# A change to a kernel

A Trainium2 kernel in raw Bass. Each change is traced through the code before it is run; then its result is given, and at the end why.

## The inputs

From the reference program:

~~~python
D_MODEL = 2048
BATCH = 1
SEQ = 512
DEPTH = 1
CHUNK = 64
SSM_WIDTH = D_MODEL // 2
SSM_GROUP = 16
N_SSM_GROUPS = SSM_WIDTH // SSM_GROUP
SSM_STATE = 64
DT_MIN = 1e-3
DT_MAX = 1e-1
HEAD_DIM = 64
N_HEADS = (D_MODEL // 2) // HEAD_DIM
N_KV_HEADS = max(1, N_HEADS // 8)
Q_PER_KV = N_HEADS // N_KV_HEADS
ATTN_WIDTH = N_HEADS * HEAD_DIM
KV_WIDTH = N_KV_HEADS * HEAD_DIM
WINDOW = 128
WINDOW_CHUNKS = WINDOW // CHUNK
KEY_BLOCK = WINDOW_CHUNKS * CHUNK
D_FF = -(-8 * D_MODEL // (3 * 256)) * 256
OFF_U = 0
OFF_Q = OFF_U + SSM_WIDTH
OFF_K = OFF_Q + ATTN_WIDTH
OFF_V = OFF_K + KV_WIDTH
OFF_GA = OFF_V + KV_WIDTH
OFF_GB = OFF_GA + D_MODEL
IN_WIDTH = OFF_GB + D_MODEL
RMS_EPS = 1e-6
NEG_INF = -1e30
kernel_name = 'hybrid_s5_swa_sink_chunk_encoder'
_drawn_inputs = setup_inputs
def setup_inputs(seed: int = 0) -> dict:
    key = jax.random.key(seed)
    ks = jax.random.split(key, 24)
    f32 = jnp.float32
    def nrm(k, shape, scale):
        return jax.random.normal(k, shape, f32) * scale
    nl, g, p, c = DEPTH, N_SSM_GROUPS, SSM_STATE, SSM_GROUP
    n_idx = jnp.arange(p, dtype=f32)
    return {
        'x': nrm(ks[0], (BATCH, SEQ, D_MODEL), 1.0),
        'norm1_g': 1.0 + nrm(ks[1], (nl, D_MODEL), 0.01),
        'w_in': nrm(ks[2], (nl, D_MODEL, IN_WIDTH), D_MODEL ** -0.5),
        'lam_re': -0.5 + nrm(ks[3], (nl, g, p), 0.01),
        'lam_im': math.pi * n_idx + nrm(ks[4], (nl, g, p), 0.01),
        'log_dt': jax.random.uniform(ks[5], (nl, g), f32, math.log(DT_MIN), math.log(DT_MAX)),
        'b_re': nrm(ks[6], (nl, g, p, c), c ** -0.5),
        'b_im': nrm(ks[7], (nl, g, p, c), c ** -0.5),
        'c_re': nrm(ks[8], (nl, g, c, p), p ** -0.5),
        'c_im': nrm(ks[9], (nl, g, c, p), p ** -0.5),
        'd_skip': nrm(ks[10], (nl, g, c), 1.0),
        'w_glu': nrm(ks[11], (nl, SSM_WIDTH, SSM_WIDTH), SSM_WIDTH ** -0.5),
        'b_glu': nrm(ks[12], (nl, SSM_WIDTH), 0.01),
        'sinks': nrm(ks[13], (nl, N_HEADS), 1.0),
        'w_a': nrm(ks[14], (nl, SSM_WIDTH, D_MODEL), SSM_WIDTH ** -0.5),
        'w_b': nrm(ks[15], (nl, ATTN_WIDTH, D_MODEL), ATTN_WIDTH ** -0.5),
        'w_o': nrm(ks[16], (nl, D_MODEL, D_MODEL), D_MODEL ** -0.5),
        'norm2_g': 1.0 + nrm(ks[17], (nl, D_MODEL), 0.01),
        'w_gate': nrm(ks[18], (nl, D_MODEL, D_FF), D_MODEL ** -0.5),
        'w_up': nrm(ks[19], (nl, D_MODEL, D_FF), D_MODEL ** -0.5),
        'w_down': nrm(ks[20], (nl, D_FF, D_MODEL), D_FF ** -0.5),
        'normf_g': 1.0 + nrm(ks[21], (D_MODEL,), 0.01),
    }
def setup_inputs(seed=0):
    import zlib
    import numpy as np
    out = dict(_drawn_inputs(seed))
    spreads = {}
    factors = {'norm1_g': 8.0,
     'lam_re': 64.0,
     'b_re': 2.934,
     'b_im': 2.974,
     'c_re': 2.954,
     'c_im': 2.958,
     'b_glu': 60.434,
     'sinks': 3.484,
     'norm2_g': 31.38,
     'normf_g': 30.548}
    for name, (base, spread) in spreads.items():
        noise = np.random.default_rng([zlib.crc32(name.encode()), seed]).standard_normal(out[name].shape)
        drawn = base * np.exp(spread * noise) if base else spread * noise
        out[name] = __import__('jax').numpy.asarray(drawn.astype(out[name].dtype))
    for name, factor in factors.items():
        out[name] = (out[name] * factor).astype(out[name].dtype)
    return out
~~~

## The kernel

This version passes the check below. Parts that the changes do not touch are left out, as marked.

~~~python
import math
from contextlib import ExitStack
import numpy as np
import concourse.bass as bass
from concourse import mybir
F32 = mybir.dt.float32
F32R = mybir.dt.float32r
ACT = mybir.ActivationFunctionType
ALU = mybir.AluOpType
AX = mybir.AxisListType
P = 128
D = 2048
T = 512
TT = T // P
KT = D // P
HALF = 1024
HT = HALF // P
IN_W = 6400
OFF_Q, OFF_K, OFF_V, OFF_GATE = 1024, 2048, 2176, 2304
DFF = 5632
UNIT = KT * P
NG, GC, NS = 64, 16, 64
L = 8
M = T // L
GP = NG // 2
GB = 8
SCAN = 7
NBLK = GP // GB
NCH, CH = 8, 64
CH_Y, CH_Z = 2, 6
PAIRS, HD = 8, 64
KEYS = 128
FB, FT = 4, 11
DK = [4, 4, 3]
NB = D // 512
EPS = 1e-6
NEG = -1e30
GELU_C = math.sqrt(2.0 / math.pi)
ROUND = 1.5 * 2.0 ** 23
TWO_PI = [6.28125, 0.0019340515136718750, 1.2556659146e-6]
KPAD = 7 * GC + L * GC
U_KV = 16
U_GATE = 18
U_GLU = 50
U_AB = 54
U_O = 70
U_FF = 86
FB_UNITS = 2 * FT + NB * len(DK)
U_END = U_FF + FB * FB_UNITS
class Chain:
    def __init__(self, eng, sem):
        self.eng, self.sem, self.base, self.n, self.saved = eng, sem, 0, 0, []
    def count(self, ins):
        ins.then_inc(self.sem, 1)
        self.n += 1
    def __call__(self, ins):
        self.count(ins)
        self.eng.wait_ge(self.sem, self.base + self.n)
    def enter(self, j, per):
        self.saved.append(self.base + self.n)
        self.base, self.n = self.saved[-1] + j * per, 0
    def leave(self, times, per):
        assert self.n == per, (self.n, per)
        self.base, self.n = self.saved.pop() + times * per, 0
def build(nc, x, norm1_g, w_in, lam_re, lam_im, log_dt, b_re, b_im, c_re, c_im, d_skip, w_glu, b_glu,
# ... lines 66 to 68 left out
    with ctx:
        base = -(-nc.sbuf_base // 32) * 32
        end = nc.sbuf_usable_end
        def at(name, shape, kb, dt=F32):
            off = base + int(kb * 1024)
            assert off + 4 * int(np.prod(shape[1:])) <= end, name
            return nc.alloc_sbuf_tensor_at(name, shape, dt, offset=off)
        def sem(name):
            return ctx.enter_context(nc.semaphore(name))
# ... lines 78 to 84 left out
        b_half = at("b_half", [P, HT], 112.6875)
        stat = at("stat", [P, 4, TT], 112.71875)
        sink = at("sink", [P, PAIRS], 112.78125)
        sink_raw = at("sink_raw", [P, 2 * PAIRS], 112.9375)
        row_max = at("row_max", [P, PAIRS], 112.8125)
        neg_max = at("neg_max", [P, PAIRS], 112.84375)
        den = at("den", [P, PAIRS], 112.875)
        sink_e = at("sink_e", [P, PAIRS], 112.90625)
        vec_raw = at("vec_raw", [48, P], 113)
        ssq_p = at("ssq_p", [P, 2, TT], 113)
        a8 = at("a8", [P, 2, 2, GP], 113.5)
        A = 114
        xt = at("xt", [P, TT, D], A)
        x1 = at("x1", [P, TT, D], A)
        q_t = at("q_t", [P, PAIRS, T], A)
        cout = at("cout", [P, 2, GB, L + 1, GC], A + 16)
        tmp = at("tmp", [P, GB * (L + 1) * GC], A + 25)
        bb_pad = at("bb_pad", [P, 2, GB, 2 * GC], A + 29.5)
        k_pad = at("k_pad", [P, 2, CH + T], A + 16)
        v_t = at("v_t", [P, CH + T], A + 20.5)
        q_c = at("q_c", [P, PAIRS, CH], A + 22.75)
        k_c = at("k_c", [P, 2, KEYS], A + 24.75)
        v_ct = at("v_ct", [P, KEYS], A + 25.75)
        v_c = at("v_c", [P, P], A + 26.25)
        gate_o = at("gate_o", [P, 2, T], A + 27)
        state = at("state", [P, M, 2, GP], A + 32)
        b_sb = at("b_sb", [P, 2, GP, GC], A + 48)
        c_sb = at("c_sb", [P, 2, GP, GC], A + 52)
        powers = at("powers", [P, L + 1, 2, GP], A + 56)
        ab_f = at("ab_f", [P, 4, GP], A + 58.25)
        p_tmp = at("p_tmp", [P, 5, GP], A + 58.75)
        sc_w = at("sc_w", [P, SCAN + 1, 2, GP], A + 88)
        sc_t = at("sc_t", [P, 2, 2, GP], A + 90)
        sc_one = at("sc_one", [P, 1, 1, 1], A + 90.5)
        par = at("par", [GP, 4, 2, NS * GC], A + 60)
        lam = at("lam", [GP, 16, 2, NS], A + 32)
        dt_r = at("dt_r", [GP, 2], A + 92)
        bs_t = at("bs_t", [P, 2, GP, GC], A + 64)
        bin_t = at("bin_t", [P, 2, GB, P], A + 60)
        k_row = at("k_row", [GP, GB, KPAD], A + 68)
        u2 = at("u2", [P, 2 * GB, M], A + 76)
        u_p = at("u_p", [P, 2, L, M], A + 80)
        b_in = at("b_in", [P, 2, GB, L, GC], A + 84)
        bias = at("bias", [P, PAIRS, KEYS], A + 48)
        score = at("score", [P, PAIRS, KEYS], A + 52)
        prob = at("prob", [P, PAIRS, KEYS], A + 56)
        prob_t = at("prob_t", [P, PAIRS, P], A + 60)
        cy = at("cy", [P, 2, GB, P], A + 64)
        toe = at("toe", [P, 2 * GB, P], A + 72)
        u2y = at("u2y", [P, 2 * GB, M], A + 80)
        y_sb = at("y_sb", [P, 2, GB, M], A + 84)
        st_c = at("st_c", [P, 2, GB, M], A + 88)
        swap = y_sb[:, 0]
        yb_hi = at("yb_hi", [P, HT, T], A + 32, F32R)
        yb_lo = at("yb_lo", [P, HT, T], A + 48, F32R)
        ya_hi = at("ya_hi", [P, HT, T], A, F32R)
        ya_lo = at("ya_lo", [P, HT, T], A + 16, F32R)
        zz = at("zz", [P, HT, T], A + 64)
        y_in = at("y_in", [P, 2, T], A + 80)
        u_in = at("u_in", [P, 2, T], A + 84)
        g_v = at("g_v", [P, 2, T], A + 88)
        gate_in = at("gate_in", [P, 2, 2, T], A + 80)
        mrg = at("mrg", [P, 2, T], A + 88)
        xn = at("xn", [P, TT, D], A + 32)
        m_hi = at("m_hi", [P, FT, T], A + 32, F32R)
        m_lo = at("m_lo", [P, FT, T], A + 54, F32R)
        ff_t = at("ff_t", [P, T], A + 76)
        ff_m = at("ff_m", [P, T], A + 78)
        normf = at("normf", [P, D], A + 84)
        xg = at("xg", [P, TT, D], 48)
        bank = [ctx.enter_context(nc.psum_tensor(f"bank{i}", [P, 512], F32)) for i in range(8)]
        raw_here = [sem("raw_here0"), sem("raw_here1")]
        hi_ready = sem("hi_ready")
        lo_ready = sem("lo_ready")
        units_done = sem("units_done")
# ... lines 160 to 163 left out
        dve_own, pool_own = sem("dve_own"), sem("pool_own")
        ssq_ready, var_ready = sem("ssq_ready"), sem("var_ready")
        root_ready, rstd_ready = sem("root_ready"), sem("rstd_ready")
        xa_ready = sem("xa_ready")
        xn_ready = sem("xn_ready")
        tr_done = sem("tr_done")
        nhi_ready, nlo_ready = sem("nhi_ready"), sem("nlo_ready")
        par_t, par_out = sem("par_t"), sem("par_out")
        dt_exp, mag_arg, mag_ready = sem("dt_exp"), sem("mag_arg"), sem("mag_ready")
        ang_ready, sin_ready, af_ready = sem("ang_ready"), sem("sin_ready"), sem("af_ready")
        vec_ready = sem("vec_ready")
# ... lines 175 to 203 left out
        def k_rows(w):
            return w[0].rearrange("(k p) n -> p k n", p=P)
# ... lines 206 to 209 left out
        def slot(tile, p, width):
            return tile[:, p, :].rearrange("p (k n) -> p k n", n=width)
        def arrived(q, p):
            return 16 * q + 16
        block = ctx.enter_context(nc.Block())
        def apart(eng):
            eng.wait_ge(vec_ready, 1)
        @block.sync
        def _(sp):
            for i, v in enumerate((lam_re, lam_im)):
                sp.dma_start(lam[:, i], v[0].rearrange("(h g) p -> g h p", h=2)).then_inc(dt_here, 16)
            with nc.allow_non_contiguous_dma(reason="64 step sizes"):
                sp.dma_start(dt_r[:, :], log_dt[0].rearrange("(h g) -> g h", h=2)).then_inc(dt_here, 16)
            for t in range(TT):
                sp.dma_start(xt[:, t, :], x_v[:, t, :]).then_inc(x_here[t], 16)
            def load(u, p, src, dst, first=False):
                if not first:
                    sp.wait_ge(lo_ready, u - 1)
                sp.dma_start(dst, src).then_inc(raw_here[p], 16)
            def load_in(b, first=False):
                cols = [b * P, b * P + NBLK * P, b * (2 * P) + OFF_Q, b * (2 * P) + (OFF_Q + P)]
                for i, c in enumerate(cols):
                    load(4 * b + i, i % 2, win_v[:, :, bass.ds(c, P)], slot(raw, i % 2, P), first=first and i < 2)
# ... lines 233 to 287 left out
        def _(pool):
# ... lines 289 to 301 left out
            def times(dst, n, xs, ys):
                def part(x0, r):
                    return powers[:, x0:x0 + n, r, :]
                def one(r):
                    return powers[:, ys:ys + 1, r, :].to_broadcast([P, n, GP])
                t = p_tmp[:, 0:n, :]
                own(v.tensor_tensor(t, part(xs, 1), one(1), ALU.mult))
                own(v.tensor_tensor(part(dst, 0), part(xs, 0), one(0), ALU.mult))
                own(v.tensor_tensor(part(dst, 0), part(dst, 0), t, ALU.subtract))
                own(v.tensor_tensor(t, part(xs, 1), one(0), ALU.mult))
                own(v.tensor_tensor(part(dst, 1), part(xs, 0), one(1), ALU.mult))
                own(v.tensor_tensor(part(dst, 1), part(dst, 1), t, ALU.add))
            times(2, 1, 1, 1)
            times(3, 2, 1, 2)
# ... lines 316 to 330 left out
            own(v.tensor_tensor(b_sb[:, 0], b_sb[:, 0], t1, ALU.subtract))
            v.tensor_tensor(b_sb[:, 1], b_sb[:, 1], t0, ALU.add).then_inc(b_scaled, 1)
            pool.memset(k_row[:, :, 0:7 * GC], 0.0).then_inc(krow_zero, 1)
            with pool.Fori(0, NBLK) as b:
# ... lines 335 to 354 left out
            def copy(dst, src):
                shape = [P] + [int(n) for n in dst.shape[1:]]
                return pool.tensor_tensor(dst, src, sc_one[:, :, :, :].to_broadcast(shape), ALU.mult)
            own(pool.memset(sc_one[:, :, :, :], 1.0))
            own(copy(sc_w[:, 0:1], state[:, 0:1]))
            with pool.Fori(0, (M - 1) // SCAN) as m:
# ... lines 361 to 363 left out
                for i in range(SCAN):
                    prev, cur = sc_w[:, i], sc_w[:, i + 1]
                    own(pool.tensor_tensor(sc_t[:, :], prev.unsqueeze(1).to_broadcast([P, 2, 2, GP]), a8[:, :],
                                           ALU.mult))
                    own(pool.tensor_tensor(cur, cur, sc_t[:, 0], ALU.add))
                    own(pool.tensor_tensor(cur, cur, sc_t[:, 1, ::-1, :], ALU.add))
                own.count(copy(sc_w[:, 0:1], sc_w[:, SCAN:]))
                own(copy(state[:, bass.ds(m * SCAN + 1, SCAN)], sc_w[:, 1:]))
# ... lines 372 to 379 left out
                        pool.tensor_copy((st_c[rows, h] if r == h else swap[rows])[:, :, 1:M],
                                         state[rows, 0:M - 1, r, bass.ds(b * GB, GB)].rearrange("p m g -> p g m")
                                         ).then_inc(st_staged, 1)
                pool.wait_ge(y_stored, 128 * b + 128)
            pool.wait_ge(zz_ready, HT)
            for i in range(2):
                pool.wait_ge(gate_st[i], 16 * 16)
            for i in range(2):
                for e in range(2):
                    pool.dma_start(gate_in[:, i, e, :], gate_s[16 * e + i]).then_inc(gin_here[i], 16)
            with pool.Fori(1, 8) as j:
                for i in range(2):
                    pool.wait_ge(mrg_ready, 2 * j + i - 1)
                    apart(pool)
                    for e in range(2):
                        pool.dma_start(gate_in[:, i, e, :], gate_s[2 * j + (16 * e + i)]).then_inc(gin_here[i], 16)
            for t in range(TT):
                pool.wait_ge(units_done, 2 + U_O + t)
                pool.dma_start(x1[:, t, :], x_v[:, t, :]).then_inc(xres_here, 16)
            pool.wait_ge(mlo_ready, KT)
            pool.dma_start(normf[:, :], normf_g.partition_broadcast(P)).then_inc(normf_here, 16)
            pool.wait_ge(normf_here, 16)
            for n in range(NB):
                cols = slice(512 * n, 512 * n + 512)
                for t in range(TT):
                    pool.wait_ge(tok_free, 4 + NB * TT * FB + TT * n + t + 1)
                    pool.tensor_tensor(xg[:, t, cols], x1[:, t, cols], normf[:, cols], ALU.mult
                                       ).then_inc(by_g_ready, 1)
        @block.scalar
        def _(act):
            run = nc.scalar.activation
            def hi(q, p, here, n=UNIT):
                act.wait_ge(raw_here[p], here)
                act.wait_ge(units_done, 2 * q + (p + 1))
                run(w_hi[:, p, 0:n], raw[:, p, 0:n], ACT.Copy).then_inc(hi_ready, 1)
            def unit_done(q, p):
                act.wait_ge(units_done, 2 * q + (p + 3))
            def square(src, t, cols, scratch, sums):
                run(scratch, src[:, t, cols], ACT.Square, accum_out=sums[:, t:t + 1]).then_inc(ssq_ready, 1)
            def early_squares(c, src, scratch):
                for t in range(TT):
                    act.wait_ge(tok_free, 4 + NB * TT * (FB if c == 2 else 0) + TT * (NB - 2) + t + 1)
                    square(src, t, slice(0, D - 512), scratch[:, t, 0:D - 512], ssq_p[:, 0])
            def norm_tile(c, t, dst, done):
                act.wait_ge(var_ready, TT * c + t + 1)
                run(stat[:, 2, t:t + 1], stat[:, 1, t:t + 1], ACT.Sqrt).then_inc(root_ready, 1)
                act.wait_ge(rstd_ready, TT * c + t + 1)
                src = x1 if c == 1 else dst
                run(dst[:, t, HALF:], src[:, t, HALF:], ACT.Copy, scale=stat[:, 3, t:t + 1]).then_inc(done, 1)
            def transposed(c, g0, q, here):
                for k in range(KT):
                    act.wait_ge(tr_done, c * KT + k + 1)
                    run(act_hi[:, k, :], bank[1 + k % 7][:, :], ACT.Copy, scale=vec_t[:, g0 + k:g0 + k + 1]
                        ).then_inc(nhi_ready, 1)
                    if k == KT // 2:
                        hi(q, 1, here)
            scratch = act_lo[:, :, :].rearrange("p (t k) n -> p t (k n)", t=TT)
            act.dma_start(ident[:, :], ident_c[:, :]).then_inc(ident_here, 16)
            for r0, v, n in ((0, norm1_g[0], KT), (16, norm2_g[0], KT),
                             (32, d_skip[0].rearrange("g c -> (g c)"), HT), (40, b_glu[0], HT)):
                act.dma_start(vec_raw[r0:r0 + n, :], v.rearrange("(k p) -> k p", p=P)).then_inc(const_here, 16)
            act.dma_start(sink_raw[:, :], sinks[0].partition_broadcast(P)).then_inc(const_here, 16)
            act.wait_ge(dt_here, 48)
            run(dt_r[:, :], dt_r[:, :], ACT.Exp).then_inc(dt_exp, 1)
            act.wait_ge(mag_arg, 1)
            run(lam[:, 2], lam[:, 2], ACT.Exp).then_inc(mag_ready, 1)
            act.wait_ge(ang_ready, 1)
            run(lam[:, 5], lam[:, 4], ACT.Sin, scale=0.5)
            run(lam[:, 6], lam[:, 4], ACT.Sin).then_inc(sin_ready, 1)
            for t in range(TT):
                act.wait_ge(x_here[t], 16)
                square(xt, t, slice(0, D), scratch[:, t], stat[:, 0])
            act.wait_ge(var_ready, TT)
            run(stat[:, 2, :], stat[:, 1, :], ACT.Sqrt).then_inc(root_ready, TT)
            act.wait_ge(rstd_ready, TT)
            for t in (2, 3):
                run(xt[:, t, HALF:], xt[:, t, HALF:], ACT.Copy, scale=stat[:, 3, t:t + 1]).then_inc(xn_ready, 1)
            hi(0, 0, arrived(0, 0))
            act.wait_ge(vec_ready, 1)
            run(b_half[:, :], vec_t[:, 40:48], ACT.Copy, scale=0.5).then_inc(read_out, 2)
            transposed(0, 0, 0, arrived(0, 1))
            def mixer_inputs(b, first):
                def step(i):
                    if not (first and i == 0):
                        hi(2 * b + (i + 1) // 2, (i + 1) % 2, arrived(2 * b + (i + 1) // 2, 0))
                    unit_done(2 * b + i // 2, i % 2)
                for i in range(2):
                    step(i)
                    if first and i == 0:
                        for e in (2, 3, 0, 1):
                            act.wait_ge(par_t, 2 + (e + 2) % 4)
                            run((b_sb if e < 2 else c_sb)[:, e % 2].rearrange("p g c -> p c g"),
                                bank[2 + e][:, :].rearrange("p (c g) -> p c g", g=GP), ACT.Copy).then_inc(par_out, 1)
                    run(u_p[:, i].rearrange("p s m -> p m s"), bank[i][:, :].rearrange("p (m s) -> p m s", s=L),
                        ACT.Copy).then_inc(read_out, 1)
                step(2)
                run(q_t[:, 2 * b, :], bank[0][:, :], ACT.Copy).then_inc(read_out, 1)
                for e in range(4):
                    act.wait_ge(bint_done, 4 * b + (e + 1))
                    run(bin_t[:, e // 2, 4 * (e % 2):4 * (e % 2) + 4, :],
                        bank[2 + e][:, :].rearrange("p (g w) -> p g w", w=P), ACT.Copy).then_inc(bint_ready, 1)
                act.wait_ge(k_done, b + 1)
                if first:
                    act.wait_ge(krow_zero, 1)
                else:
                    act.wait_ge(tab_stored, 48 * b)
                for e in range(2):
# ... lines 487 to 505 left out
            act.dma_start(k_pad[0:64, 1, CH:], k_pad[64:P, 1, CH:]).then_inc(kv_dup, 16)
            act.dma_start(bias[:, :, :], alibi_c[:, :, :]).then_inc(bias_here, 16)
            hi(9, 0, arrived(9, 0))
            unit_done(8, 1)
            run(v_t[:, CH:], bank[1][:, :], ACT.Copy).then_inc(read_out, 1)
            def load_y(t):
                h, b = t // NBLK, t % NBLK
                if t == 0:
                    act.wait_ge(y_stored, 16 * L * NBLK)
                elif t >= 2:
                    act.wait_ge(zz_ready, t - 1)
                for dst, src in ((y_in, y_s), (u_in, u_s)):
                    act.dma_start(dst[:, t % 2, :], src[b, h * P:(h + 1) * P].rearrange("c t m -> c (t m)")
                                  ).then_inc(yin_here[t % 2], 16)
            def z_hi(tiles):
                for n in tiles:
                    act.wait_ge(zz_ready, n + 1)
                    run(act_hi[:, n, :], zz[:, n, :], ACT.Copy, scale=0.5).then_inc(zhi_ready, 1)
            def gates(n, first=False, y=None, z=None):
                q0 = 2 * n + U_GATE // 2
                def gate(i):
# ... lines 527 to 542 left out
                    if not (first and i < 2):
                        act.wait_ge(gate_st[i % 2], 32 * n + 16 * (i // 2))
                    run(gate_o[:, i % 2, :], bank[i % 2][:, :], ACT.Tanh, scale=0.5).then_inc(read_out, 1)
                    act.wait_ge(read_out, 4 * n + (U_GATE + i + 3))
                    act.dma_start(gate_s[4 * n + i], gate_o[:, i % 2, :]).then_inc(gate_st[i % 2], 16)
                    if z is not None:
                        act.wait_ge(y_arg, z + i + 1)
                        run(g_v[:, i % 2, :], g_v[:, i % 2, :], ACT.Tanh, scale=GELU_C).then_inc(y_tanh, 1)
                gate(0)
                act.wait_ge(scores_done, n + 1)
                run(v_c[:, :], bank[6][:, 0:P], ACT.Copy).then_inc(vc_ready, 1)
                act.wait_ge(neg_ready, n + 1)
                for j in range(PAIRS):
                    run(prob[:, j, :], score[:, j, :], ACT.Exp, bias=neg_max[:, j:j + 1], accum_out=den[:, j:j + 1])
                run(sink_e[:, :], sink_e[:, :], ACT.Exp).then_inc(exps, 1)
                gate(1)
# ... lines 559 to 564 left out
            def y_part(b, h):
                act.wait_ge(y_done, 2 * b + (h + 1))
                run(y_sb[:, h], bank[7][:, :].rearrange("p (g m) -> p g m", m=M), ACT.Copy).then_inc(y_ev, 1)
                if h == 1:
                    act.wait_ge(y_ev, 2 * b + 2)
                    for t in range(L):
                        act.dma_start(y_s[b, :, t, :].rearrange("(j c) m -> c j m", c=GC),
                                      y_sb[16 * t:16 * t + 16].rearrange("p h g m -> p (h g) m")
                                      ).then_inc(y_stored, 16)
# ... lines 574 to 587 left out
            for i in range(4):
# ... lines 589 to 592 left out
                for e in range(2):
                    n = 2 * i + e
                    if i > 0:
                        act.wait_ge(yalo_ready, n - 1)
                    run(g_v[:, e, :], bank[2 * e + i % 2][:, :], ACT.Tanh, scale=0.5, bias=b_half[:, n:n + 1]
                        ).then_inc(read_out if e else glu_t, 1)
                for e in range(2):
                    n = 2 * i + e
                    act.wait_ge(glu_m, n + 1)
                    run(ya_hi[:, n, :], g_v[:, e, :], ACT.Copy, scale=0.25).then_inc(yahi_ready, 1)
            def merge(j, last=False):
                q = U_AB // 2 + j
                for i in range(2):
                    if i == 0:
                        hi(q, 1, 32 * j + (arrived(U_AB // 2, 1) + 16))
                    elif last:
                        hi(q + 1, 0, arrived(q + 1, 0) + 128)
                    else:
                        hi(q + 1, 0, 32 * j + (arrived(U_AB // 2, 0) + 48))
                    act.wait_ge(mrg_ready, 2 * j + (i + 1))
                    run(act_hi[:, 2 * j + i, :], mrg[:, i, :], ACT.Copy, scale=0.5).then_inc(mhi_ready, 1)
            with act.Fori(0, 7) as j:
                merge(j)
            merge(7, last=True)
            def here(q):
                return 16 * q + (16 + 128)
            def out_block(n, last=False):
                for i in range(4):
                    q = 2 * n + (U_O + i + 1) // 2
                    hi(q, (i + 1) % 2, here(q))
                    if last and i == 2:
                        early_squares(1, x1, xn)
# ... lines 625 to 627 left out
            for t in range(TT):
                act.wait_ge(tok_free, 4 + (NB - 1) * TT + t + 1)
                square(x1, t, slice(D - 512, D), xn[:, t, D - 512:], ssq_p[:, 1])
                norm_tile(1, t, xn, xn_ready)
            transposed(1, KT, U_FF // 2, here(U_FF // 2))
            def ff_block(f, first=False, last=False):
                q0 = f * (FB_UNITS // 2) + U_FF // 2
                def tiles(j, first=False):
                    if not first:
                        hi(q0 + j, 1, here(q0 + j))
                    unit_done(q0 + j, 0)
                    run(ff_t[:, :], bank[0][:, :], ACT.Tanh, scale=0.5).then_inc(ff_tanh, 1)
                    hi(q0 + j + 1, 0, here(q0 + j + 1))
                    act.wait_ge(up_read, f * FT + j + 2)
                    run(m_hi[:, j, :], ff_m[:, :], ACT.Copy, scale=0.5).then_inc(ffhi_ready, 1)
                if first:
                    tiles(0, first=True)
                with act.Fori(1 if first else 0, FT) as j:
                    tiles(j)
                def down(n, very_last=False):
                    for u in range(6):
                        if not (very_last and u == 5):
                            q = q0 + FT + 3 * n + (u + 1) // 2
                            full = u % 3 != 1
                            hi(q, (u + 1) % 2, here(q), UNIT if full else DK[2] * 512)
                        if very_last and u == 2:
                            early_squares(2, x1, scratch)
                if last:
                    down(0)
                    down(1, True)
                else:
                    with act.Fori(0, 2) as n:
                        down(n)
            ff_block(0, first=True)
            with act.Fori(1, FB - 1) as f:
                ff_block(f)
            ff_block(FB - 1, last=True)
            for t in range(TT):
                act.wait_ge(tok_free, 4 + NB * TT * (FB + 1) - TT + t + 1)
                square(x1, t, slice(D - 512, D), scratch[:, t, D - 512:], ssq_p[:, 1])
                norm_tile(2, t, xg, out_ready)
                act.wait_ge(out_ready, 2 * t + 2)
                act.dma_start(out_v[:, t, :], xg[:, t, :]).then_inc(out_st, 16)
        @block.vector
        def _(dve):
            v = nc.vector
            own = Chain(dve, dve_own)
            def lo(u, p, n=UNIT):
                dve.wait_ge(hi_ready, u + 1)
                v.tensor_tensor(w_lo[:, p, 0:n], raw[:, p, 0:n], w_hi[:, p, 0:n].bitcast(F32), ALU.subtract
                                ).then_inc(lo_ready, 1)
            def transposed(c, g0, u):
                for k in range(KT):
                    dve.wait_ge(nhi_ready, c * KT + k + 1)
                    v.scalar_tensor_tensor(act_lo[:, k, :], bank[1 + k % 7][:, :], vec_t[:, g0 + k:g0 + k + 1],
                                           act_hi[:, k, :].bitcast(F32), ALU.mult, ALU.subtract
                                           ).then_inc(nlo_ready, 1)
                    if k == KT // 2:
                        lo(u, 1)
            def norm_tile(c, t, dst, done):
                dve.wait_ge(ssq_ready, TT * 2 * c + t + 1)
                own(v.tensor_tensor(stat[:, 0, t:t + 1], ssq_p[:, 0, t:t + 1], ssq_p[:, 1, t:t + 1], ALU.add))
                v.tensor_scalar(stat[:, 1, t:t + 1], stat[:, 0, t:t + 1], 1.0 / D, EPS, ALU.mult, ALU.add
                                ).then_inc(var_ready, 1)
                dve.wait_ge(root_ready, TT * c + t + 1)
                if c == 2:
                    dve.wait_ge(by_g_ready, NB * TT - TT + t + 1)
                v.reciprocal(stat[:, 3, t:t + 1], stat[:, 2, t:t + 1]).then_inc(rstd_ready, 1)
                dve.wait_ge(rstd_ready, TT * c + t + 1)
                src = x1 if c == 1 else dst
                v.tensor_scalar(dst[:, t, 0:HALF], src[:, t, 0:HALF], stat[:, 3, t:t + 1], None, ALU.mult
                                ).then_inc(done, 1)
            dve.wait_ge(dt_here, 48)
            dve.wait_ge(dt_exp, 1)
            for h in range(2):
                v.tensor_scalar(lam[:, 3, h], lam[:, 1, h], dt_r[:, h:h + 1], None, ALU.mult)
            for h in range(2):
                ins = v.tensor_scalar(lam[:, 2, h], lam[:, 0, h], dt_r[:, h:h + 1], None, ALU.mult)
            ins.then_inc(mag_arg, 1)
            dve.wait_ge(mag_arg, 1)
            own(v.tensor_scalar(lam[:, 4], lam[:, 3], 1.0 / (2.0 * math.pi), ROUND, ALU.mult, ALU.add))
            own(v.tensor_scalar(lam[:, 7], lam[:, 4], -ROUND, None, ALU.add))
            for part in TWO_PI:
                own(v.scalar_tensor_tensor(lam[:, 3], lam[:, 7], -part, lam[:, 3], ALU.mult, ALU.add))
            v.tensor_scalar(lam[:, 4], lam[:, 3], 3.1415925, -3.1415925, ALU.min, ALU.max).then_inc(ang_ready, 1)
            dve.wait_ge(sin_ready, 1)
            dve.wait_ge(mag_ready, 1)
            own(v.tensor_tensor(lam[:, 7], lam[:, 5], lam[:, 5], ALU.mult))
            own(v.tensor_scalar(lam[:, 7], lam[:, 7], -2.0, 1.0, ALU.mult, ALU.add))
            own(v.tensor_tensor(lam[:, 8], lam[:, 2], lam[:, 7], ALU.mult))
            own(v.tensor_tensor(lam[:, 9], lam[:, 2], lam[:, 6], ALU.mult))
            own(v.tensor_scalar(lam[:, 3], lam[:, 8], -1.0, None, ALU.add))
            own(v.tensor_tensor(lam[:, 4], lam[:, 0], lam[:, 0], ALU.mult))
            own(v.tensor_tensor(lam[:, 5], lam[:, 1], lam[:, 1], ALU.mult))
            own(v.tensor_tensor(lam[:, 4], lam[:, 4], lam[:, 5], ALU.add))
            own(v.reciprocal(lam[:, 12], lam[:, 4]))
            for out_, (i0, i1), (i2, i3), op in ((10, (3, 0), (9, 1), ALU.add), (11, (9, 0), (3, 1), ALU.subtract)):
                own(v.tensor_tensor(lam[:, 5], lam[:, i0], lam[:, i1], ALU.mult))
                own(v.tensor_tensor(lam[:, 6], lam[:, i2], lam[:, i3], ALU.mult))
                own(v.tensor_tensor(lam[:, 7], lam[:, 5], lam[:, 6], op))
                ins = v.tensor_tensor(lam[:, out_], lam[:, 7], lam[:, 12], ALU.mult)
                if out_ == 10:
                    own(ins)
# ... lines 731 to 736 left out
            for e in range(2):
                v.tensor_copy(sink[64 * e:64 * e + 64, :], sink_raw[64 * e:64 * e + 64, e::2])
            dve.wait_ge(ssq_ready, TT)
            v.tensor_scalar(stat[:, 1, :], stat[:, 0, :], 1.0 / D, EPS, ALU.mult, ALU.add).then_inc(var_ready, TT)
            dve.wait_ge(root_ready, TT)
            v.reciprocal(stat[:, 3, :], stat[:, 2, :]).then_inc(rstd_ready, TT)
            dve.wait_ge(rstd_ready, TT)
            for t in range(TT):
                v.tensor_scalar(xt[:, t, 0:HALF], xt[:, t, 0:HALF], stat[:, 3, t:t + 1], None, ALU.mult
                                ).then_inc(xa_ready, 1)
            for t in (0, 1):
                v.tensor_scalar(xt[:, t, HALF:], xt[:, t, HALF:], stat[:, 3, t:t + 1], None, ALU.mult
                                ).then_inc(xn_ready, 1)
            lo(0, 0)
# ... lines 751 to 753 left out
            def tables(b, first):
                def blk(tile, r):
                    return tile[:, r, bass.ds(b * GB, GB), :]
                def pw(r, l0, n):
                    return powers[:, l0:l0 + n, r, bass.ds(b * GB, GB)].rearrange("p l g -> p g l")
                def product(out_, a, ar, pr, n, l0):
                    shape = [P, GB, n, GC]
                    return v.tensor_tensor(out_, blk(a, ar).unsqueeze(2).to_broadcast(shape),
                                           pw(pr, l0, n).unsqueeze(3).to_broadcast(shape), ALU.mult)
                if not first:
                    lo(4 * b + 1, 1)
# ... lines 765 to 793 left out
                own(product(b_in[:, 1], b_sb, 0, 1, L, 0))
                v.tensor_tensor(b_in[:, 1], b_in[:, 1], bt, ALU.add).then_inc(tab_b, 1)
                lo(4 * b + 3, 1)
                lo(4 * b + 4, 0)
# ... lines 798 to 811 left out
            def gelu_arg(t):
                i = t % 2
                dve.wait_ge(yin_here[i], 32 * (t // 2 + 1))
                own(v.scalar_tensor_tensor(y_in[:, i, :], u_in[:, i, :], vec_t[:, 32 + t:33 + t], y_in[:, i, :],
                                           ALU.mult, ALU.add))
                own(v.tensor_tensor(g_v[:, i, :], y_in[:, i, :], y_in[:, i, :], ALU.mult))
                own(v.tensor_scalar(g_v[:, i, :], g_v[:, i, :], 0.044715, 1.0, ALU.mult, ALU.add))
                v.tensor_tensor(g_v[:, i, :], g_v[:, i, :], y_in[:, i, :], ALU.mult).then_inc(y_arg, 1)
            def gelu(t):
                i = t % 2
                dve.wait_ge(y_tanh, t + 1)
                v.scalar_tensor_tensor(zz[:, t, :].rearrange("p (m t) -> p t m", t=L),
                                       g_v[:, i, :].rearrange("p (t m) -> p t m", t=L), 1.0,
                                       y_in[:, i, :].rearrange("p (t m) -> p t m", t=L), ALU.add, ALU.mult
                                       ).then_inc(zz_ready, 1)
            def z_lo(tiles):
                for n in tiles:
                    dve.wait_ge(zhi_ready, n + 1)
                    v.scalar_tensor_tensor(act_lo[:, n, :], zz[:, n, :], 0.5, act_hi[:, n, :].bitcast(F32),
                                           ALU.mult, ALU.subtract).then_inc(zlo_ready, 1)
            def attend(n, first=False, z=None):
                u0 = 4 * n + U_GATE
                def lo_gelu(i):
                    lo(u0 + i + 1, (i + 1) % 2)
                    if z is not None:
                        if i > 0:
                            gelu(z + i - 1)
                        gelu_arg(z + i)
# ... lines 840 to 844 left out
                for e in range(2):
                    own(v.tensor_tensor(score[:, 4 * e:4 * e + 4, :],
                                        bank[2 + e][:, :].rearrange("p (j w) -> p j w", w=KEYS),
                                        bias[:, 4 * e:4 * e + 4, :], ALU.add))
                if first:
                    own(v.memset(score[:, :, 0:CH], NEG))
# ... lines 851 to 855 left out
                dve.wait_ge(exps, n + 1)
                own(v.tensor_tensor(den[:, :], den[:, :], sink_e[:, :], ALU.add))
                own(v.reciprocal(den[:, :], den[:, :]))
                v.tensor_tensor(prob[:, :, :], prob[:, :, :], den[:, :].unsqueeze(2).to_broadcast([P, PAIRS, KEYS]),
# ... lines 860 to 885 left out
            for i in range(4):
# ... lines 887 to 889 left out
                for e in range(2):
# ... lines 891 to 893 left out
                    else:
                        dve.wait_ge(read_out, u + 3)
                    v.scalar_tensor_tensor(g_v[:, e, :], g_v[:, e, :], 1.0, zz[:, n, :], ALU.add, ALU.mult
                                           ).then_inc(glu_m, 1)
                for e in range(2):
                    n = 2 * i + e
                    dve.wait_ge(yahi_ready, n + 1)
                    v.scalar_tensor_tensor(ya_lo[:, n, :], g_v[:, e, :], 0.25, ya_hi[:, n, :].bitcast(F32),
                                           ALU.mult, ALU.subtract).then_inc(yalo_ready, 1)
            v.memset(stat[:, 2, :], 0.0).then_inc(tok_free, TT)
            with dve.Fori(0, 8) as j:
                own.enter(j, 2)
                for i in range(2):
                    u = 2 * j + (U_AB + i)
                    lo(u + 1, (i + 1) % 2)
                    dve.wait_ge(gin_here[i], 32 * j + 32)
                    dve.wait_ge(units_done, u + 3)
                    own(v.scalar_tensor_tensor(mrg[:, i, :], gate_in[:, i, 0, :], 1.0, bank[i][:, :],
                                               ALU.add, ALU.mult))
                    v.scalar_tensor_tensor(gate_in[:, i, 1, :], gate_in[:, i, 1, :], 1.0, bank[2 + i][:, :],
                                           ALU.add, ALU.mult).then_inc(read_out, 1)
                    dve.wait_ge(read_out, u + 3)
                    v.tensor_tensor(mrg[:, i, :], mrg[:, i, :], gate_in[:, i, 1, :], ALU.add).then_inc(mrg_ready, 1)
                    dve.wait_ge(mhi_ready, 2 * j + (i + 1))
                    v.scalar_tensor_tensor(act_lo[:, 2 * j + i, :], mrg[:, i, :], 0.5,
                                           act_hi[:, 2 * j + i, :].bitcast(F32), ALU.mult, ALU.subtract
                                           ).then_inc(mlo_ready, 1)
                own.leave(8, 2)
            def add_tile(t, n, w, done):
                if t < TT - 1:
                    dve.wait_ge(tok_done, 3 * done + (t + 1))
                else:
                    dve.wait_ge(units_done, w)
                cols = bass.ds(n * 512, 512)
                v.tensor_tensor(x1[:, t, cols], x1[:, t, cols], bank[4 + t][:, :], ALU.add).then_inc(tok_free, 1)
            def add_up(n, w, done):
                for t in range(TT):
                    add_tile(t, n, w, done)
            def out_split(n):
                for i in range(4):
                    lo(4 * n + (U_O + i + 1), (i + 1) % 2)
            with dve.Fori(0, NB - 1) as n:
                out_split(n)
                dve.wait_ge(xres_here, 16 * TT)
                add_up(n, 4 * n + (U_O + 4 + 2), n)
            n = NB - 1
            out_split(n)
            for t in range(TT):
                add_tile(t, n, 4 * n + U_O + 4 + 2, n)
                norm_tile(1, t, xn, xa_ready)
            transposed(1, KT, U_FF + 1)
            v.memset(stat[:, 0, :], 0.0).then_inc(ff_read, 1)
            v.memset(stat[:, 1, :], 0.0).then_inc(up_read, 1)
            def ff_block(f, first=False, last=False):
                u0 = f * FB_UNITS + U_FF
                def tiles(j, first=False):
                    t = f * FT + j
                    if not first:
                        lo(2 * j + u0 + 1, 1)
                    dve.wait_ge(ff_tanh, t + 1)
                    v.scalar_tensor_tensor(ff_m[:, :], ff_t[:, :], 1.0, bank[0][:, :], ALU.add, ALU.mult
                                           ).then_inc(ff_read, 1)
                    lo(2 * j + u0 + 2, 0)
                    dve.wait_ge(units_done, 2 * j + u0 + 4)
                    dve.wait_ge(ff_read, t + 2)
                    v.tensor_tensor(ff_m[:, :], ff_m[:, :], bank[1][:, :], ALU.mult).then_inc(up_read, 1)
                    dve.wait_ge(up_read, t + 2)
                    dve.wait_ge(ffhi_ready, t + 1)
                    v.scalar_tensor_tensor(m_lo[:, j, :], ff_m[:, :], 0.5, m_hi[:, j, :].bitcast(F32),
                                           ALU.mult, ALU.subtract).then_inc(fflo_ready, 1)
                    dve.wait_ge(fflo_ready, t + 1)
                if first:
                    tiles(0, first=True)
                with dve.Fori(1 if first else 0, FT) as j:
                    tiles(j)
                def down(n, very_last=False):
                    for i in range(2):
                        for e in range(3):
                            x_ = 3 * i + e
                            if not (very_last and x_ == 5):
                                lo(6 * n + (x_ + 1) + u0 + 2 * FT, (x_ + 1) % 2, DK[2] * 512 if e == 1 else UNIT)
                        c = 2 * n + i
                        w, done = 6 * n + (3 * i + 3 + 2) + u0 + 2 * FT, f * NB + 2 * n + (i + NB)
                        if very_last and i == 1:
                            for t in range(TT):
                                add_tile(t, c, w, done)
                                norm_tile(2, t, xg, out_ready)
                        else:
                            add_up(c, w, done)
                if last:
                    down(0)
                    down(1, True)
                else:
                    with dve.Fori(0, 2) as n:
                        down(n)
            ff_block(0, first=True)
            with dve.Fori(1, FB - 1) as f:
                ff_block(f)
            ff_block(FB - 1, last=True)
        @block.tensor
        def _(pe):
            mm = nc.tensor.matmul
            def three(out_, a_hi, a_lo, b_hi, b_lo, first, last):
                mm(out_, a_hi, b_hi, start=first, stop=False)
                mm(out_, a_hi, b_lo, start=False, stop=False)
                return mm(out_, a_lo, b_hi, start=False, stop=last)
            def unit_here(u):
                pe.wait_ge(lo_ready, u + 1)
            def tile_unit(u, p, out_, between=None):
                unit_here(u)
                for k in range(KT):
                    if between is not None:
                        between(k)
                    ins = three(out_, slot(w_hi, p, P)[:, k], slot(w_lo, p, P)[:, k], act_hi[:, k], act_lo[:, k],
                                k == 0, k == KT - 1)
                ins.then_inc(units_done, 1)
            def in_unit(u, p, between=None):
                pe.wait_ge(read_out, u + 1)
                tile_unit(u, p, bank[p][:, :], between)
            def transpose(src, t, k):
                return nc.tensor.transpose(bank[1 + k % 7][:, t * P:(t + 1) * P], src[:, t, k * P:(k + 1) * P],
                                           ident[:, :])
# ... lines 1016 to 1040 left out
            for i in range(4):
                ins = nc.tensor.transpose(bank[0][:, i * GP:(i + 1) * GP],
                                          lam[:, 8 + i].rearrange("g h p -> g (h p)"), ident[0:GP, 0:GP])
            ins.then_inc(par_t, 1)
            pe.wait_ge(const_here, 80)
# ... lines 1046 to 1178 left out
            def ff_tiles(f, j, first=False):
                u0 = f * FB_UNITS + U_FF
                if not first:
                    pe.wait_ge(ff_read, f * FT + j + 1)
                    tile_unit(2 * j + u0, 0, bank[0][:, :])
                pe.wait_ge(up_read, f * FT + j + 1)
                tile_unit(2 * j + u0 + 1, 1, bank[1][:, :])
            def ff_down(f):
                u0 = f * FB_UNITS + U_FF
                with pe.Fori(0, 2) as n:
                    for i in range(2):
                        for e in range(3):
                            x_ = 3 * i + e
                            pe.wait_ge(fflo_ready, f * FT + min(4 * e + 4, FT))
                            tok_unit(6 * n + x_ + u0 + 2 * FT, x_ % 2, 4 * e, DK[e], m_hi, m_lo, e == 0, e == 2,
                                     TT * NB + f * (TT * NB) + n * (2 * TT) + i * TT)
            ff_tiles(0, 0, first=True)
# ... lines 1196 to 1202 left out
_INS = ["x", "norm1_g", "w_in", "lam_re", "lam_im", "log_dt", "b_re", "b_im", "c_re", "c_im", "d_skip", "w_glu",
        "b_glu", "sinks", "w_a", "w_b", "w_o", "norm2_g", "w_gate", "w_up", "w_down", "normf_g"]
def alibi():
    dist = np.abs(np.arange(CH)[:, None] + (KEYS - CH) - np.arange(KEYS)[None, :]).astype(np.float32)
    heads = 2 * PAIRS
    slopes = (2.0 ** (-8.0 * np.arange(1, heads + 1) / heads)).astype(np.float32)
    b = -(slopes.reshape(PAIRS, 2)[:, :, None, None] * dist)
    return np.ascontiguousarray(b.transpose(1, 2, 0, 3).reshape(P, PAIRS, KEYS), dtype=np.float32)
def kernel(**inputs):
# ... lines 1212 to 1217 left out
    args = [nc.dram_tensor(n, a.shape, F32, kind="ExternalInput").ap() for n, a in arrays.items()]
    for n, shape in (("u_s", (NBLK, 2 * P, L, M)), ("cout_s", (NBLK, P, 2, GB, P)),
                     ("kp_s", (NBLK, GC, 2, GB, KPAD)), ("y_s", (NBLK, 2 * P, L, M)), ("gate_s", (32, P, T))):
        args.append(nc.dram_tensor(n, shape, F32).ap())
    args.append(nc.dram_tensor("out", (1, T, D), F32, kind="ExternalOutput").ap())
# ... lines 1223 to 1226 left out
~~~

## The check

Each version is built for the chip and then run in the instruction-level simulator with its race detector on. The run must end, and the outputs must be finite and agree with the reference within bounds. A version can fail by a data race, a semaphore race, a deadlock, NaN or inf, wrong values, a read of memory that it has not written, or a refusal by the build. The simulator fills memory that was never written with NaN and refuses most reads of bytes that still belong to an earlier tile.

## Change 1, to the kernel above

~~~diff
--- before.py
+++ after.py
@@ -119,6 +119,7 @@
         par = at("par", [GP, 4, 2, NS * GC], A + 60)
         lam = at("lam", [GP, 16, 2, NS], A + 32)
         dt_r = at("dt_r", [GP, 2], A + 92)
+        root_t = at("root_t", [P, 1], A + 93)
         bs_t = at("bs_t", [P, 2, GP, GC], A + 64)
         bin_t = at("bin_t", [P, 2, GB, P], A + 60)
         k_row = at("k_row", [GP, GB, KPAD], A + 68)
@@ -414,15 +415,20 @@
                 run(w_hi[:, p, 0:n], raw[:, p, 0:n], ACT.Copy).then_inc(hi_ready, 1)
             def unit_done(q, p):
                 act.wait_ge(units_done, 2 * q + (p + 3))
+            def root_table(x_):
+                run(root_t[0:x_.shape[0], :], x_, ACT.Sqrt)
             def square(src, t, cols, scratch, sums):
                 run(scratch, src[:, t, cols], ACT.Square, accum_out=sums[:, t:t + 1]).then_inc(ssq_ready, 1)
             def early_squares(c, src, scratch):
+                root_table(stat[:, 1, 0:1])
                 for t in range(TT):
                     act.wait_ge(tok_free, 4 + NB * TT * (FB if c == 2 else 0) + TT * (NB - 2) + t + 1)
                     square(src, t, slice(0, D - 512), scratch[:, t, 0:D - 512], ssq_p[:, 0])
             def norm_tile(c, t, dst, done):
-                act.wait_ge(var_ready, TT * c + t + 1)
-                run(stat[:, 2, t:t + 1], stat[:, 1, t:t + 1], ACT.Sqrt).then_inc(root_ready, 1)
+                act.wait_ge(ssq_ready, TT * 2 * c + t + 1)
+                act.wait_ge(var_ready, TT * (c + 1))
+                run(stat[:, 2, t:t + 1], ssq_p[:, 1, t:t + 1], ACT.Sqrt, scale=1.0 / D, bias=stat[:, 1, t:t + 1]
+                    ).then_inc(root_ready, 1)
                 act.wait_ge(rstd_ready, TT * c + t + 1)
                 src = x1 if c == 1 else dst
                 run(dst[:, t, HALF:], src[:, t, HALF:], ACT.Copy, scale=stat[:, 3, t:t + 1]).then_inc(done, 1)
@@ -446,6 +452,8 @@
             act.wait_ge(ang_ready, 1)
             run(lam[:, 5], lam[:, 4], ACT.Sin, scale=0.5)
             run(lam[:, 6], lam[:, 4], ACT.Sin).then_inc(sin_ready, 1)
+            act.wait_ge(mag_ready, 1)
+            root_table(lam[:, 2, 0, 0:1])
             for t in range(TT):
                 act.wait_ge(x_here[t], 16)
                 square(xt, t, slice(0, D), scratch[:, t], stat[:, 0])
@@ -684,11 +692,11 @@
                                            ).then_inc(nlo_ready, 1)
                     if k == KT // 2:
                         lo(u, 1)
+            def early_var(c):
+                dve.wait_ge(ssq_ready, TT * 2 * c)
+                v.tensor_scalar(stat[:, 1, :], ssq_p[:, 0, :], 1.0 / D, EPS, ALU.mult, ALU.add
+                                ).then_inc(var_ready, TT)
             def norm_tile(c, t, dst, done):
-                dve.wait_ge(ssq_ready, TT * 2 * c + t + 1)
-                own(v.tensor_tensor(stat[:, 0, t:t + 1], ssq_p[:, 0, t:t + 1], ssq_p[:, 1, t:t + 1], ALU.add))
-                v.tensor_scalar(stat[:, 1, t:t + 1], stat[:, 0, t:t + 1], 1.0 / D, EPS, ALU.mult, ALU.add
-                                ).then_inc(var_ready, 1)
                 dve.wait_ge(root_ready, TT * c + t + 1)
                 if c == 2:
                     dve.wait_ge(by_g_ready, NB * TT - TT + t + 1)
@@ -938,6 +946,7 @@
                 add_up(n, 4 * n + (U_O + 4 + 2), n)
             n = NB - 1
             out_split(n)
+            early_var(1)
             for t in range(TT):
                 add_tile(t, n, 4 * n + U_O + 4 + 2, n)
                 norm_tile(1, t, xn, xa_ready)
@@ -975,6 +984,7 @@
                         c = 2 * n + i
                         w, done = 6 * n + (3 * i + 3 + 2) + u0 + 2 * FT, f * NB + 2 * n + (i + NB)
                         if very_last and i == 1:
+                            early_var(2)
                             for t in range(TT):
                                 add_tile(t, c, w, done)
                                 norm_tile(2, t, xg, out_ready)
~~~

### Trace

1. Hunks in order.
- `root_t`: new tensor, [P, 1] fp32 (4 bytes a partition), at A + 93 = 207 KiB above `base`.
- Scalar engine: `root_table` runs a Sqrt into `root_t`. `early_squares` calls it on `stat[:, 1, 0:1]`. `norm_tile` waits `ssq_ready` and `var_ready`, then takes the root of `ssq_p[:, 1, t]`/D + `stat[:, 1, t]`.
- Scalar prologue: a self-wait on `mag_ready`, then `root_table(lam[:, 2, 0, 0:1])`.
- Vector engine: new `early_var(c)`; `norm_tile` loses one wait, one `own` add and one `tensor_scalar` with its `var_ready` increment.
- `early_var(1)` goes after the last `out_split`, and `early_var(2)` before the last tile loop.

2. Does `root_t` fit, and does anything share its bytes? Offset is base + 207·1024 = base + 211968, ending at base + 211972. The Trainium skill puts usable space at about 208 KiB = 212992 bytes, which leaves 1020 bytes for `base`. The values of `nc.sbuf_base` and `nc.sbuf_usable_end` are not printed, so the sum stays approximate. Neighbours: `dt_r` occupies A+92 plus 8 bytes; `st_c`, `mrg`, `g_v` and `normf` end at A+92; `sc_one` is at A+90.5; `m_lo` ends at A+76. No printed tensor reaches A+93. Lines 78 to 84 are left out and may hold further tensors; the printed ones that follow start near 112 KiB.

3. Are the new operands legal? `x_.shape[0]` is 32 for `lam[:, 2, 0, 0:1]` and 128 for `stat[:, 1, 0:1]`. Outputs are [32, 1] and [128, 1] from partition 0. The new Sqrt takes an immediate scale and a [128, 1] bias, which the skill's description of ACTIVATE allows. All are fp32 in SBUF.

4. Does the prologue root read finished data? `run(lam[:, 2], lam[:, 2], ACT.Exp).then_inc(mag_ready, 1)` comes earlier on the same engine, and `act.wait_ge(mag_ready, 1)` waits for its completion. No cycle arises, since the increment needs only `mag_arg`. The value is an exponential, hence non-negative. Printed vector code after `sin_ready` writes rows 3, 4, 5, 6, 7, 8, 9, 10, 11 and 12 of `lam`, never row 2. `state` reuses A+32 later. Its first writers are unseen, but printed mixer work depends on `hi(0, 0, ...)` and `nhi_ready`, both issued after this root on a strict FIFO engine.

5. `ssq_ready` counts: prologue squares give 4; early squares c=1 reach 8; late squares c=1 reach 12; early squares c=2 reach 16; late reach 20. `early_var(1)` waits 8 and `early_var(2)` waits 16, exactly all partial sums in `ssq_p[:, 0, :]`. Scalar `norm_tile(1, 0)` waits 9, `norm_tile(1, 3)` waits 12, `norm_tile(2, 0)` waits 17 and `norm_tile(2, 3)` waits 20: each is the square issued just before it. So the accumulator result in `ssq_p[:, 1, t]` has landed. One engine makes every increment, so no other increment can satisfy a wait.

6. `var_ready`: prologue 4, `early_var(1)` 8, `early_var(2)` 12. The scalar waits TT*(c+1) are 8 and 12. `root_ready` still rises by one per tile: t=0 at c=1 gives 5 = TT*1+0+1, and the last at c=2 gives 12. The vector waits agree.

7. Can `early_var(1)` deadlock? The vector engine has finished three `add_up`s, so `tok_free` is 4 + 12 = 16. `early_squares(1)` needs 4 + 8 + t + 1 = 13 to 16. All four `lo` calls in `out_split` precede `early_var(1)`. The scalar step i=3, which feeds the last `lo`, lies after `early_squares` and that needs no later vector work. The squares are therefore already issued when the vector engine arrives. The scalar then wants `tok_free` 4 + 12 + t + 1 = 17 for t=0, from the first `add_tile`, which follows `early_var`. No circle. Lines 625 to 627 and `tok_unit` are hidden.

8. And `early_var(2)`? `tok_free` is 4 + 16 = 20 after the output projection, 68 after f=0..2, 76 after `down(0)` and 80 after c=2 in `down(1, True)`. `early_squares(2)` needs 4 + 64 + 8 + t + 1 = 77 to 80. Before that `add_up`, the vector engine's `lo` calls for x_=0, 1, 2 need scalar `hi` at u=0, 1, 2, all before `early_squares`. Its x_=3 and 4 calls need u=3 and 4, after it, and by then 80 has been posted. Then the wait for 16 is met.

9. Does a `stat[:, 1]` write collide with a scalar read? At c=1 `root_table(stat[:, 1, 0:1])` reads the prologue variance, covered by `act.wait_ge(var_ready, TT)`. It precedes the four squares whose count `early_var(1)` awaits, so that overwrite is ordered. Bias reads in `norm_tile(1, t)` precede the `root_ready` increments that the vector engine awaits before `v.memset(stat[:, 1, :], 0.0)`. At c=2 the root reads those zeros after `up_read` waits of at least 2, and sqrt(0) is finite. `early_var(2)` again follows via count 16.

10. What did the removed waits protect? `dve.wait_ge(ssq_ready, ...)` kept the vector write of `xn[:, t, 0:HALF]` behind the squares that use `xn` as scratch. Now `root_ready` is incremented by an activation issued after `act.wait_ge(ssq_ready, ...)`, so the order still holds. The reads of `x1[:, t, 0:HALF]` follow vector adds whose `tok_free` the scalar engine awaited before `root_ready`; the same chain covers them. Removing `own` shifts later counts only, with no `enter`/`leave` around these calls.

11. Is `ssq_p[:, 0, :]` overwritten while read? The c=1 read finishes before `var_ready` 8, which the scalar engine awaits long before `early_squares(2)`. For `root_t`, its three writes sit on one FIFO engine with waits on own later counts between them (for example `ssq_ready` 9 between the second and third). Nothing reads it.

12. Values: root = sqrt(s1/D + s0/D + eps), the same quantity as before apart from rounding. `stat[:, 0, :]` is no longer used past the prologue, and its memset is harmless.

13. Weighing: counts, orders and values close on printed lines. The riskiest new access is the bias read of `stat[:, 1, t:t + 1]` against `early_var`, closed by `act.wait_ge(var_ready, TT * (c + 1))` before it and `dve.wait_ge(root_ready, ...)` after it. The remaining doubt is the space margin at 207 KiB and the hidden lines. The forecast is that the version should pass.

Verdict before the run: it passes the check (chance of passing: 91 in 100).

### Result

The version passed the check.

## Why change 1 passed

A near version failed with a data race:

~~~text
RaceCondition: Single-core race (core 0)
READ(lam_90) without proper synchronization with prior op WRITE(lam_90) which is Activation instruction #8, but this READ is only synchronized with Activation instructions through #7.
Prior Instruction I-1084 : ACT Activation wait:S[mag_arg]>=1 out=[dt.float32@lam_90_set+256:[[2048, 32], [1, 128]]] in=[dt.float32@lam_90_set+256:[[2048, 32], [1, 128]], 0, 1, 0] func=ActivationFunctionType.Exp  update:S[mag_ready]++1
Current Instruction I-1088 : ACT Activation out=[dt.float32@root_t_92_set:[[1, 32], [1, 1]]] in=[dt.float32@lam_90_set+256:[[2048, 32], [1, 1]], 0, 1, 0] func=ActivationFunctionType.Sqrt 
~~~

From that version to this one:

~~~diff
--- before.py
+++ after.py
@@ -453,4 +453,5 @@
             run(lam[:, 5], lam[:, 4], ACT.Sin, scale=0.5)
             run(lam[:, 6], lam[:, 4], ACT.Sin).then_inc(sin_ready, 1)
+            act.wait_ge(mag_ready, 1)
             root_table(lam[:, 2, 0, 0:1])
             for t in range(TT):
~~~

The easiest place to break is the new prologue read. `run(lam[:, 2], lam[:, 2], ACT.Exp).then_inc(mag_ready, 1)` writes the row, and `root_table(lam[:, 2, 0, 0:1])` reads its first column on the same engine. Before this change the only printed wait on `mag_ready` was the vector engine's. `act.wait_ge(mag_ready, 1)` now orders the read after the Exp's completion.

The near version differs only by lacking that wait. Its message names exactly this pair: I-1084, the Exp that updates `S[mag_ready]`, and I-1088, the Sqrt into `root_t`. The two Sin activations between them add no wait on the Exp, and issue order was not accepted as synchronization ("only synchronized with Activation instructions through #7").

The rule comes from the message. The Trainium skill agrees: on trn2 a ScalarE accumulator output used as the next operation's `scale` was read stale without a semaphore.

The late roots hold as well. `act.wait_ge(var_ready, TT * (c + 1))` and `act.wait_ge(ssq_ready, TT * 2 * c + t + 1)` cover both operands. `dve.wait_ge(root_ready, TT * c + t + 1)` still comes before the vector write into the squares' scratch.

The trace in hindsight. Step 4 decided it: it named the Exp as writer and the `mag_ready` wait as the line that orders the new read, the pair in the near version's message. Step 13 ranked the `stat[:, 1, t:t + 1]` bias read as riskiest, and that read is closed too. Recounted: `ssq_ready` 4, 8, 12, 16, 20; `var_ready` 4, 8, 12; `tok_free` 16, then 80. Steps 2 and 7 left doubts on unprinted lines: space or overlap at A + 93, and `tok_unit`. The pass settles both for the build and the simulator; a run on a chip is not run.

To carry over. When a change adds an activation that reads what an earlier activation on the same engine wrote, look for an explicit drain, or for a wait by that engine on the completion count of the writer or of a later activation on that engine, or on a count that another engine raises after it has waited for the writer; issue order, or another engine's wait with no signal back, does not supply it.
